# A change to a kernel

A Trainium2 kernel in raw Bass. Each change is traced through the code before it is run; then its result is given, and at the end why.

## The inputs

From the reference program:

~~~python
D_MODEL = 1024
BATCH = 1
SEQ = 256
DEPTH = 2
N_MIXERS = 2
N_MLSTM = (DEPTH + 1) // 2
N_HGRN = DEPTH // 2
CHUNK = 64
M_HEADS = 8
M_DV = D_MODEL // M_HEADS
M_DQK = M_DV // 2
M_QK = M_HEADS * M_DQK
M_V = M_HEADS * M_DV
M_PROJ = 2 * M_QK + 2 * M_V + 2 * M_HEADS
CONV_K = 4
IGATE_CAP = 15.0
HG_EXPAND = 128
HG_HEADS = D_MODEL // HG_EXPAND
HG_DK = HG_EXPAND
HG_DV = D_MODEL // HG_HEADS
HG_PROJ = 2 * HG_HEADS * HG_DK + 2 * D_MODEL
D_FF = 2816
N_EXPERTS = 8
TOP_K = 2
D_FF_EXPERT = D_FF // 2
EPS = 1e-6
NEG = -1e30
F_FLOOR = 1e-30
DEPTH_2 = 1
MEM_LEN = 256
MOBA_HEADS = 8
MOBA_HEAD_DIM = 64
MOBA_BLOCK = 256
MOBA_TOPK = 3
FOX_HEADS = 8
FOX_HEAD_DIM = 64
MEM_HEADS = 4
MEM_HEAD_DIM = 128
Q_BLOCK = 128
ROPE_THETA = 500000.0
ROPE_FRACTION_DIV = 4
N_BRANCHES = 3
D_FF_2 = ((-((-8 * D_MODEL) // 3)) + 255) // 256 * 256
NORM_EPS = 1e-6
MOBA_WIDTH = MOBA_HEADS * MOBA_HEAD_DIM
FOX_WIDTH = FOX_HEADS * FOX_HEAD_DIM
MEM_WIDTH = MEM_HEADS * MEM_HEAD_DIM
def setup_inputs(seed=0):
    out = dict(first_inputs(seed))
    for name, value in second_inputs(seed + 1).items():
        if name != "x":
            out[name + "_2"] = value
    return out
def setup_inputs(seed=0):
    import zlib
    import numpy as np
    out = dict(_drawn_inputs(seed))
    spreads = {}
    factors = {'norm1_w': 3.685,
     'norm2_w': 2.859,
     'm_i_bias': 8.0,
     'm_conv_b': 8.0,
     'm_norm_w': 6.537,
     'h_norm_w': 4.588,
     'g_q_moba_2': 4.199,
     'g_k_moba_2': 5.651,
     'g_q_fox_2': 4.697,
     'g_k_fox_2': 4.615,
     'g_q_mem_2': 8.0,
     'g_k_mem_2': 8.0,
     'g_mem_2': 5.847,
     'b_forget_2': 32.272}
    for name, (base, spread) in spreads.items():
        noise = np.random.default_rng([zlib.crc32(name.encode()), seed]).standard_normal(out[name].shape)
        drawn = base * np.exp(spread * noise) if base else spread * noise
        out[name] = jnp.asarray(drawn.astype(out[name].dtype))
    for name, factor in factors.items():
        out[name] = (out[name] * factor).astype(out[name].dtype)
    return out
~~~

## The kernel

This version passes the check below. Parts that the changes do not touch are left out, as marked.

~~~python
from contextlib import ExitStack
import numpy as np
import concourse.bass as bass
from concourse import mybir
SEQ, D = 256, 1024
KT = D // 128
TT = SEQ // 128
M_HEADS, M_DQK, M_DV = 8, 64, 128
M_QK, M_V = M_HEADS * M_DQK, M_HEADS * M_DV
H_HEADS, H_D = 8, 128
D_FF, N_EXPERTS = 2816, 8
D_GROUP = D_FF // 2
# ... lines 13 to 25 left out
C_ID, C_CAUSAL, C_CAUSALT, C_COS, C_SIN, C_FOX, C_RANK, C_LEVEL = 0, 128, 256, 384, 400, 416, 434, 448
C_COLS = C_LEVEL + (LEVELS + 1) * 128
BRANCHES = ((0, A_HEADS, A_D, True, False), (A_HEADS, A_HEADS, A_D, True, True),
            (2 * A_HEADS, C_HEADS, C_D, False, False))
# ... lines 30 to 37 stand in the diff
PAIR_ATT = PAIR_MOE + E_PAIRS * N_EXPERTS + 2 + 2 + 2 + 7 + 1 + 6
PAIR_FFN2 = PAIR_ATT + 12 + 2 + 2 + 2
HEAD_OF = tuple((b, h) for b, (_, n, _, _, _) in enumerate(BRANCHES) for h in range(n))
# ... lines 41 to 47 left out
ATT_UNITS = (gate_units(0) + gate_units(1) + gate_units(2)
# ... lines 49 to 52 left out
assert ATT_SLOTS == N_HEADS + 2 and len(ATT_UNITS) == ATT_INSIDE + 6
# ... lines 54 to 61 left out
    return 6 if u < ATT_INSIDE else (0, 2, 6)[(u - ATT_INSIDE) % 3]
FEATURE_TPS = (2, 4, 6, 8, 10, 12, 14, 16, 24, 26)
# ... lines 64 to 72 stand in the diff
    return 4 + h % 2
def t_bank_s(gh):
# ... lines 75 to 77 left out
def shape_constants():
# ... lines 79 to 86 left out
    ang = np.arange(SEQ, dtype=np.float32)[:, None] * inv.astype(np.float32)[None, :]
# ... lines 88 to 102 left out
def build(nc, t, out):
# ... lines 104 to 106 left out
    with ctx:
# ... lines 108 to 116 left out
        AF = sb("AF", [128, KT, SEQ])
        AH = sb("AH", [128, KT, SEQ], fr)
        AL = sb("AL", [128, KT, SEQ], fr)
        HH = sb("HH", [128, 12, SEQ], fr)
        HL = sb("HL", [128, 12, SEQ], fr)
        acc = sb("acc", [128, 3, UNIT])
        TS = sb("TS", [128, TT, D])
        GB = sb("GB", [128, 2, D])
        Z = sb("Z", [128, 10240])
        cst = sb("cst", [128, C_COLS])
        ones = sb("ones", [128, SEQ])
# ... lines 128 to 137 left out
        ident = cst[:, C_ID:C_ID + 128]
        ps = ctx.enter_context(nc.psum_tensor("ps", [128, 8, 512], fp))
# ... lines 140 to 160 left out
        w_used = sem("w_used")
        ada_used = sem("ada_used")
        ada_sum, gate_in = sem("ada_sum"), sem("gate_in")
        ps_free = sem("ps_free")
# ... lines 165 to 176 left out
        v_set = sem("v_set")
        col_tp, cols_set = sem("col_tp"), sem("cols_set")
# ... lines 179 to 184 left out
        head_out = sem("head_out")
# ... lines 186 to 217 left out
        gate_bias = [[GB[:, 0, :], GB[:, 1, :]], [Z[:, 5120:6144], Z[:, 8448:9472]]]
# ... lines 219 to 246 left out
        class Walk:
# ... lines 248 to 262 left out
            def next_pair(self):
                p, b = self.pair, self.pb
                self.pair, self.pb = p + 1, (b + 1) % 4
                return p, 2 * b
            def after_groups(self, n, pairs=8):
                w = Walk()
                w.slot, w.hl, w.pb, w.ada, w.depth = self.slot, self.hl, self.pb, self.ada, self.depth
                w.uses = [c + n * (18 // self.depth) for c in self.uses]
                w.unit, w.pair = self.unit + n * 18, self.pair + n * pairs
                w.hidden = self.hidden + (n * 6 if pairs == 8 else 0)
                w.free_at = {(w.slot + k) % w.depth: (w_lo, w.unit - w.depth + k + 1) for k in range(w.depth)}
                return w
# ... lines 275 to 280 left out
        def at_least(eng, s, v):
            if not isinstance(v, int) or v > 0:
                eng.wait_ge(s, v)
        block = ctx.enter_context(nc.Block())
        @block.sync
        def _(sp):
            w = Walk()
            def load(w, src, n, view):
                slot, _ = w.next_raw()
# ... lines 290 to 294 left out
            def t_unit(w, wm, c0, n):
                slot = load(w, wm[:, 0:KT, c0:c0 + n], KT * n, lambda r: r.rearrange("p (k n) -> p k n", k=KT))
                u, _ = w.next_unit()
                w.free_at[slot] = (w_lo, u + 1)
            def m_unit(w, wm, k0, nk, c0, n=512):
                slot = load(w, wm[:, k0:k0 + nk, c0:c0 + n], nk * n, lambda r: r.rearrange("p (k n) -> p k n", k=nk))
                u, _ = w.next_unit()
                w.free_at[slot] = (w_lo, u + 1)
            def ada_unit(w, layer, chunk, k):
                slot = load(w, ada_w[layer][k, :, chunk * UNIT:(chunk + 1) * UNIT], UNIT, lambda r: r)
                w.ada += 1
                w.free_at[slot] = (ada_used, w.ada)
# ... lines 307 to 332 left out
                ada_unit(w, 0, 0, k)
            units = [lambda c=c: t_unit(w, m_in, 256 * c, 256) for c in range(4)]
# ... lines 335 to 341 stand in the diff
                    units[taken]()
                    taken += 1
# ... lines 344 to 353 left out
            assert w.slot == 0
# ... lines 355 to 357 left out
            with sp.Fori(0, N_EXPERTS - 1) as e:
                v = w.after_groups(e)
# ... lines 360 to 362 left out
            w = w.after_groups(N_EXPERTS - 1)
# ... lines 364 to 373 left out
            for kind, b, c, k0 in ATT_UNITS:
                if kind == "g":
# ... lines 376 to 379 left out
            with sp.Fori(0, 2) as e:
                half(w.after_groups(e), ("w_gate_2", "w_up_2", "w_down_2"), e)
# ... lines 382 to 385 left out
        def _(pool):
            pool.memset(ones[:, :], 1.0).then_inc(ones_set, 1)
# ... lines 388 to 399 left out
        def _(act):
# ... lines 401 to 479 left out
            def expert_input(v, n, tiles):
                for q in range(2):
                    act.wait_ge(e_gather, n + q + 1)
                    _, bank = v.next_pair()
                    for k in range(4):
                        kk = 4 * q + k
                        c0 = SEQ * (k % 2)
# ... lines 487 to 490 left out
            def expert(v, e, tiles):
                first = v.unit - LEAD
                banks = [2 * ((v.pb + i) % 4) for i in range(E_PAIRS)]
# ... lines 494 to 503 left out
                for j in range(LEAD, 18 + LEAD):
# ... lines 505 to 507 left out
                    if j == 14:
                        v.pb = (v.pb + 9) % 4
# ... lines 510 to 531 left out
            for g in range(2):
                act.dma_start(gate_bias[0][g], t["ada_b"][0:1, D * (2 + 3 * g):D * (3 + 3 * g)].to_broadcast([128, D]))\
                   .then_inc(gate_in, 16)
            skip_raw(w, 8)
            def take(order):
                for kind in order:
                    if kind == "a":
                        skip_raw(w, 1)
                    else:
                        hi(w)
# ... lines 542 to 563 stand in the diff
                ins.then_inc(v_set, 1)
# ... lines 565 to 571 stand in the diff
                act.activation(og[:, :, 512 * c:512 * c + 512], ps[:, 6:8, :], ACT.Tanh, scale=0.5).then_inc(ogs_set, 1)
                act.wait_ge(ogs_set, c + 1)
                act.sem_inc(ps_free, 1)
            def squares_of(h):
                act.wait_ge(head_out, h + 1)
                for i in range(TT):
# ... lines 578 to 580 left out
                        ins.then_inc(sq_done, 1)
                    else:
# ... lines 583 to 590 stand in the diff
                    at_least(act, m_pt, h - 1)
                    bank = m_bank_s(h)
# ... lines 593 to 595 left out
                if slot == M_HEADS - 1:
                    root(8)
# ... lines 598 to 605 stand in the diff
            second_half(vec[:, V_MNORM:V_MNORM + 8])
            his(w, 2)
            for _ in range(LEAD):
# ... lines 609 to 613 left out
            for g in range(2):
                act.dma_start(gate_bias[1][g], t["ada_b"][1:2, D * (2 + 3 * g):D * (3 + 3 * g)].to_broadcast([128, D]))\
                   .then_inc(gate_in, 16)
            w.pair, w.pb = PAIR_FFN, PAIR_FFN % 4
            group(w, lambda j: skip_raw(w, 1), LEAD)
            for _ in range(LEAD):
# ... lines 620 to 645 left out
            for i in range(TT):
                act.wait_ge(head_out, M_HEADS + i + 1)
# ... lines 648 to 692 left out
            for j in range(7):
# ... lines 694 to 698 left out
                if j in NORM_BEHIND:
# ... lines 700 to 703 left out
                    act.activation(tok(GB[:, 0, :]), src, ACT.Square).then_inc(sq_done, 1)
                    root(2 * (512 // NORMED[n][2]))
            first_unit = w.unit - LEAD
            def exponential(gh):
                _, _, dh, causal, _ = BRANCHES[HEAD_OF[gh][0]]
# ... lines 709 to 717 left out
            def gate(u):
                _, b, c, _ = ATT_UNITS[u]
# ... lines 720 to 723 left out
                act.sem_inc(ps_free, 1)
# ... lines 725 to 738 left out
            w.pair, w.pb = PAIR_FFN2, PAIR_FFN2 % 4
# ... lines 740 to 743 left out
        def _(pe):
            w = Walk()
            stage = [0]
            def pair(w):
                p, bank = w.next_pair()
                at_least(pe, ps_free, p - 3)
                return bank
# ... lines 751 to 759 left out
            def t_unit(w, bank, n=256):
# ... lines 761 to 764 left out
                for f in range(n // 128):
                    for k in range(KT):
                        if k % 4 == 0:
                            input_half(k // 4)
                        ins = three(ps[:, bank, SEQ * f:SEQ * (f + 1)], wh[:, k, 128 * f:128 * (f + 1)],
                                    wl[:, k, 128 * f:128 * (f + 1)], AH[:, k, :], AL[:, k, :], k == 0, k == KT - 1)
                ins.then_inc(w_used, 1)
            def m_unit(w, bank, k0, nk, kts, sh=AH, sl=AL, s0=0, n=512, tiles=TT):
                u, h = w.next_unit()
                if sh is AH:
# ... lines 775 to 785 left out
            def m_matrix(w, chunks, kts=KT, sh=AH, sl=AL, s0=0):
                for _ in range(chunks):
# ... lines 788 to 795 stand in the diff
                    for k in range(4):
                        for i in range(TT):
                            ins = pe.transpose(ps[:, bank + k // 2, SEQ * (k % 2) + 128 * i:SEQ * (k % 2) + 128 * (i + 1)],
                                               TS[:, i, 512 * q + 128 * k:512 * q + 128 * (k + 1)], ident)
                    ins.then_inc(tp_done, 1)
# ... lines 801 to 805 left out
            def ada_cols(bank, c0, chunk, n0, n):
                for f in range(n):
                    ins = pe.matmul(ps[:, bank, c0 + f:c0 + f + 1], acc[:, chunk, n0 + 128 * f:n0 + 128 * (f + 1)],
                                    ones[:, 0:1], start=True, stop=True)
                return ins
            def ada_rows(bank, chunk, n0):
                for c in range(2):
                    ins = pe.matmul(ps[:, bank + c, :], ones[:, 0:128], acc[:, chunk, n0 + 512 * c:n0 + 512 * (c + 1)],
                                    start=True, stop=True)
                return ins
            def ada_gates(w, which):
                for g in which:
                    bank = pair(w)
                    if g == 1:
                        ada_cols(bank, 0, 1, 1024, 8)
                        ada_cols(bank, 8, 2, 0, 8).then_inc(ada_sum, 1)
                    else:
                        ada_rows(bank, 1 + g // 2, 512 * g).then_inc(ada_sum, 1)
            def group(w):
                done = w.hidden
                for c, (_, n) in enumerate(COLS):
# ... lines 827 to 836 left out
            def gather(w, tiles):
                for q in range(2):
                    bank = pair(w)
                    for k in range(4):
                        for i in range(TT):
                            ins = pe.matmul(ps[:, bank + k // 2, SEQ * (k % 2):SEQ * (k % 2) + 128 * tiles],
# ... lines 843 to 845 left out
            def expert(w, e, tiles):
                def hidden_tp(bank, c):
                    pe.wait_ge(e_prod, 3 * e + c + 1)
                    for b in range(E_COLS[c][1] // 128):
                        for j in range(tiles):
                            c0 = SEQ * (b % 2) + 128 * j
                            ins = pe.transpose(ps[:, bank + b // 2, c0:c0 + 128],
                                               e_hid[:, c % 2, j, 128 * b:128 * (b + 1)], ident)
                    ins.then_inc(e_tp, 1)
                bank = pair(w)
                for i in range(TT):
                    for j in range(tiles):
                        ins = pe.transpose(ps[:, bank, SEQ * j + 128 * i:SEQ * j + 128 * (i + 1)],
                                           chosen[:, i, 128 * j:128 * (j + 1)], ident)
                ins.then_inc(place_tp, 1)
                pe.wait_ge(e_in, e + 1)
                for c, (_, n) in enumerate(E_COLS):
                    for _ in range(2):
# ... lines 864 to 892 left out
            pe.transpose(ps[:, bank, 0:128], TS[:, 1, 0:128], ident)
            pe.transpose(ps[:, bank + 1, 0:96], TS[0:96, 1, 128:256], cst[0:96, C_ID:C_ID + 96]).then_inc(rows_t, 1)
# ... lines 895 to 902 stand in the diff
            t_unit(w, bank)
            pe.wait_ge(small_in, 15 * 16)
            for k in range(KT):
                ins = pe.matmul(ps[0:40, gate_bank, 0:SEQ], wsm[:, k, 0:40], AF[:, k, :], start=k == 0, stop=k == KT - 1)
# ... lines 907 to 920 left out
            def m_scores(h):
                bank = m_bank_s(h)
                at_least(pe, m_pt, h - 1)
# ... lines 924 to 934 left out
            def m_values(h):
                bank = m_bank_o(h)
                at_least(pe, head_out, h - 1)
# ... lines 938 to 943 left out
            def m_gate_half(n):
                c, k0, i = n // 4, 4 * (n // 2 % 2), n % 2
# ... lines 946 to 952 stand in the diff
                    u, h_ = w.unit - 1, (w.hl - 1) % N_HL
                wh = whi[:, h_, :].rearrange("p (k n) -> p k n", k=4)
                wl = wlo[:, h_, :].rearrange("p (k n) -> p k n", k=4)
                for k in range(4):
                    kk = k0 + k
                    ins = three(ps[:, 6 + i, :], AH[:, kk, 128 * i:128 * (i + 1)], AL[:, kk, 128 * i:128 * (i + 1)],
                                wh[:, k, :], wl[:, k, :], kk == 0, kk == KT - 1)
                if i:
                    ins.then_inc(w_used, 1)
# ... lines 962 to 1001 stand in the diff
                group(w)
            pe.wait_ge(ada_used, 48)
# ... lines 1004 to 1010 stand in the diff
                t_unit(w, bank)
# ... lines 1012 to 1030 left out
            for i in range(TT):
                bank = pair(w)
                if i == 0:
                    pe.wait_ge(ps_free, w.pair - 1)
                for h in range(H_HEADS):
                    o = ps[:, bank + h // 4, 128 * (h % 4):128 * (h % 4) + 128]
                    ins = pe.matmul(o, at[:, 2 * h + i, :], hv[:, i, 128 * h:128 * h + 128], start=True, stop=i == 0)
# ... lines 1038 to 1047 stand in the diff
                for k in range(KT):
                    ins = pe.matmul(ps[:, bank, 8 * i:8 * i + 8], AF[:, k, 128 * i:128 * (i + 1)], wsm[:, k, 40:48],
# ... lines 1050 to 1053 left out
            for i in range(TT):
                if i:
                    pe.matmul(ps[:, bank, 8:16], ones[:, 0:128], oh[:, 0, 0, :], start=True, stop=False)
                pe.matmul(ps[:, bank, 8 * i:8 * i + 8], upto, oh[:, 0, i, :], start=i == 0, stop=True)
            for i in range(TT):
                ins = pe.matmul(ps[:, bank, 16:24], ones[:, 0:128], oh[:, 0, i, :], start=i == 0, stop=i == TT - 1)
            ins.then_inc(small_mm, 1)
            pe.wait_ge(crowd_set, 1)
            crowd = pe.value_load(crowded[0:1, 0:1], min_val=0, max_val=1)
# ... lines 1063 to 1068 stand in the diff
            with pe.If(crowd > 0):
                experts(TT)
# ... lines 1071 to 1081 stand in the diff
                pe.wait_ge(qk_ready, n + 1)
                bank = pair(w)
                for k in range(4):
                    for i in range(TT):
                        ins = pe.transpose(ps[:, bank + k // 2, SEQ * (k % 2) + 128 * i:SEQ * (k % 2) + 128 * (i + 1)],
                                           src[:, i, 128 * k:128 * (k + 1)], ident)
                ins.then_inc(tp_done, 1)
            for j in range(7):
                m_matrix(w, 1)
                if j == 0:
                    bank = pair(w)
                    for k in range(KT):
                        ins = pe.matmul(ps[0:40, bank, 0:SEQ], wsm[:, k, 48:88], AF[:, k, :], start=k == 0, stop=k == KT - 1)
# ... lines 1095 to 1100 stand in the diff
            pe.wait_ge(ps_free, w.pair)
            def scores(gh):
                b, h = HEAD_OF[gh]
                _, _, dh, causal, fox = BRANCHES[b]
# ... lines 1105 to 1108 left out
                at_least(pe, t_exp, gh - 1)
# ... lines 1110 to 1121 left out
            def prob_transposes(gh):
                causal = BRANCHES[HEAD_OF[gh][0]][3]
                bank = t_bank_s(gh) + 1
                at_least(pe, t_pt, gh - 1)
# ... lines 1126 to 1128 left out
                for c_in, c_out in cuts:
                    ins = pe.transpose(ps[:, bank, c_out:c_out + 128], p[:, c_in:c_in + 128], ident)
                ins.then_inc(t_tp, 1)
            def head_values(gh):
                b, h = HEAD_OF[gh]
                _, _, dh, causal, _ = BRANCHES[b]
                ro = dh * (h % (128 // dh))
                bank = t_bank_o(OUT_OF[gh])
                if ro == 0:
                    at_least(pe, t_y, OUT_OF[gh] - 1)
# ... lines 1139 to 1147 left out
            def stream_half(u, i):
                kind, b, c, k0 = ATT_UNITS[u]
                if i == 0:
                    if kind == "b":
                        pe.wait_ge(t_y, 4 * b + 4)
                    if k0 == 0:
                        p, _ = w.next_pair()
                        pe.wait_ge(ps_free, p if u < ATT_INSIDE else p - 2)
# ... lines 1156 to 1159 left out
                sh, sl, s0, kts = (AH, AL, k0, KT) if kind == "g" else (HH, HL, 4 * b, 4)
# ... lines 1161 to 1176 left out
                    head_values(slot - 2)
            for u in range(ATT_INSIDE, len(ATT_UNITS)):
# ... lines 1179 to 1184 stand in the diff
                for k in range(4):
                    for i in range(TT):
# ... lines 1187 to 1196 stand in the diff
                group(w.after_groups(e))
        @block.vector
        def _(dve):
# ... lines 1200 to 1207 left out
            def free(w, ins):
                w.next_pair()
                ins.then_inc(ps_free, 1)
                dve.wait_ge(ps_free, w.pair)
            def bank_of(w):
                return 2 * w.pb
            def lo(w, n=UNIT):
                s, _ = w.next_raw()
# ... lines 1216 to 1219 left out
            def los(w, k):
                for _ in range(k):
                    lo(w)
            def ada_unit(w, layer, chunk, k):
                s, full = w.next_raw()
                at_least(dve, ada_used, w.ada)
# ... lines 1226 to 1228 left out
                else:
                    ins = dve.scalar_tensor_tensor(acc[:, chunk, :], raw_at[s], cond[:, k:k + 1], acc[:, chunk, :],
                                                   ALU.mult, ALU.add)
                ins.then_inc(ada_used, 1)
                w.ada += 1
            def root(n, width, c0=0):
                m, y, s = ms[:, c0:c0 + n], rs[:, c0:c0 + n], nt[:, c0:c0 + n]
                link(dve.tensor_scalar(m, ss[:, c0:c0 + n], 1.0 / width, EPS, ALU.mult, ALU.add))
# ... lines 1237 to 1241 left out
                link(dve.tensor_scalar(s, s, -0.5, 1.5, ALU.mult, ALU.add))
# ... lines 1243 to 1252 left out
            def to_features(w, scale=None, shift=None, split=True, factor=1.0):
                for q in range(2):
                    counts["tp"] += 1
                    if q:
# ... lines 1257 to 1260 left out
                        dve.sem_inc(ps_free, 1)
# ... lines 1262 to 1267 left out
                    bank = bank_of(w)
                    for k in range(4):
                        kk = 4 * q + k
                        src = ps[:, bank + k // 2, SEQ * (k % 2):SEQ * (k % 2) + SEQ]
                        if scale is None:
                            ins = dve.tensor_scalar(AF[:, kk, :], src, factor, None, ALU.mult)
                        elif shift is None:
                            ins = dve.tensor_scalar(AF[:, kk, :], src, scale[:, kk:kk + 1], None, ALU.mult)
                        else:
                            ins = dve.tensor_scalar(AF[:, kk, :], src, scale[:, kk:kk + 1], shift[:, kk:kk + 1],
                                                    ALU.mult, ALU.add)
                    free(w, ins)
# ... lines 1280 to 1290 left out
            def norm_scale(scale_cols, norm_cols):
                link(dve.scalar_tensor_tensor(scl, scale_cols, 1.0, norm_cols, ALU.add, ALU.mult))
# ... lines 1293 to 1303 left out
            def out_matrix(w, n_ready, ahead):
                first = w.unit - LEAD
                for c in range(2):
# ... lines 1307 to 1311 left out
                    bank = bank_of(w)
                    cut = slice(512 * c, 512 * c + 512)
                    tmp = tok(flatA[:, 1024 * c:1024 * c + 1024])
                    for i in range(TT):
                        ins = dve.tensor_tensor(tmp[:, i, :], ps[:, bank + i, :], GB[:, 0, cut], ALU.mult)
                    free(w, ins)
                    ins = dve.tensor_tensor(X[:, :, cut], X[:, :, cut], tmp, ALU.add)
                both(ins, x_ready, n_ready)
            def columns(w, m0, layer, f0):
                bank = bank_of(w)
# ... lines 1322 to 1327 stand in the diff
                    if g == 1:
# ... lines 1329 to 1337 stand in the diff
                n = 2 * COLS[c][1]
                free(w, dve.tensor_tensor(hid[:, c % 2, 0:n], sil[:, c % 2, 0:n], ps[:, bank + 1, 0:n], ALU.mult))
                hh = HH[:, 2 * c:2 * c + n // SEQ, :].rearrange("p k t -> p (k t)")
                hl = HL[:, 2 * c:2 * c + n // SEQ, :].rearrange("p k t -> p (k t)")
                link(dve.tensor_copy(hh, hid[:, c % 2, 0:n]))
                dve.tensor_tensor(hl, hid[:, c % 2, 0:n], hh.bitcast(fp), ALU.subtract).then_inc(hid_done, 1)
            def evac_d(w, first_unit, c):
                dve.wait_ge(w_used, first_unit + 12 + 3 * (c + 1))
                bank = bank_of(w)
                cut = slice(512 * c, 512 * c + 512)
                for i in range(TT):
                    ins = dve.scalar_tensor_tensor(Y[:, i, cut], ps[:, bank + i, :], gcur[:, i:i + 1], Y[:, i, cut],
                                                   ALU.mult, ALU.add)
                free(w, ins)
# ... lines 1352 to 1386 left out
            free(w, dve.tensor_copy(adab[:, :], ps[:, 1, 0:96]))
# ... lines 1388 to 1395 left out
            dve.tensor_copy(identb[:, :], ident)
            dve.tensor_copy(maskb[:, :, :], cst[:, C_CAUSAL:C_CAUSAL + 256].rearrange("p (a n) -> p a n", a=2))\
               .then_inc(consts_set, 1)
            def take(order):
                for kind in order:
                    if kind == "a":
                        ada_unit(w, 0, w.ada // 8, w.ada % 8)
                    else:
                        lo(w)
            take(M_BEFORE[0:1])
            dve.wait_ge(ada_sum, 1)
            columns(w, 0, 0, 0)
            norm_scale(mod[:, 1, :], vec[:, V_NORM1:V_NORM1 + 8])
            dve.sem_inc(mod_set, 1)
# ... lines 1410 to 1422 stand in the diff
            link(dve.scalar_tensor_tensor(rows[:, 5, :], rows[:, 0, :], 15.0, rows[:, 2, :], ALU.mult, ALU.subtract))
            link(dve.tensor_tensor_scan(rows[:, 6, :], ones[0:8, :], rows[:, 5, :], 0.0, ALU.mult, ALU.max))
            dve.tensor_tensor(rows[:, 7, :], rows[:, 2, :], rows[:, 6, :], ALU.add).then_inc(g_vec, 1)
            take(M_BEFORE[6:7])
            def convolve(q):
                dve.wait_ge(w_used, 2 * q + 2)
                bank = bank_of(w)
                for tap in range(CONV_K):
                    for k in range(4):
                        kk = 4 * q + k
                        x_ = ps[:, bank + k // 2, SEQ * (k % 2):SEQ * (k % 2) + SEQ - tap]
                        wc = vec[:, V_CONVW + 8 * (CONV_K - 1 - tap) + kk:V_CONVW + 8 * (CONV_K - 1 - tap) + kk + 1]
                        if tap == 0:
                            ins = dve.tensor_scalar(qk[:, kk, :], x_, wc, vec[:, V_CONVB + kk:V_CONVB + kk + 1],
                                                    ALU.mult, ALU.add)
                        else:
                            ins = dve.scalar_tensor_tensor(qk[:, kk, tap:], x_, wc, qk[:, kk, tap:], ALU.mult, ALU.add)
                    if tap < CONV_K - 1:
                        link(ins)
                free(w, ins)
                dve.sem_inc(conv_done, 1)
            convolve(0)
            take(M_BEFORE[7:9])
            convolve(1)
            take(M_BEFORE[9:11])
            w.next_pair()
            dve.wait_ge(col_tp, 1)
            bank = bank_of(w)
            both(dve.tensor_copy(col[:, 48:80], ps[:, bank, 0:32]), cols_set, 1)
            w.next_pair()
            dve.sem_inc(ps_free, 1)
            take(M_BEFORE[11:])
            w.next_pair()
            def m_weights(h):
                dve.wait_ge(m_exp, h + 1)
                at_least(dve, m_o, h - 1)
                dve.scalar_tensor_tensor(pt[:, h % 2, :], ps[:, m_bank_s(h) + 1, 0:384], M_DQK ** -0.5, em[:, h % 2, :],
                                         ALU.mult, ALU.mult).then_inc(m_pt, 1)
            def m_divide(h):
# ... lines 1462 to 1470 left out
                both(ins, head_out, h + 1)
            def gate_heads(c):
                dve.wait_ge(ogs_set, c + 1)
                cut = slice(512 * c, 512 * c + 512)
                link(dve.scalar_tensor_tensor(og[:, :, cut], og[:, :, cut], 1.0, TS[:, :, cut], ALU.add, ALU.mult))
# ... lines 1476 to 1485 left out
            for slot in range(M_HEADS + 1):
                if slot >= 2:
                    m_divide(slot - 2)
                if slot < M_HEADS:
                    m_weights(slot)
                if slot == 6:
                    gate_heads(0)
                if slot == M_HEADS - 1:
# ... lines 1494 to 1510 stand in the diff
            out_matrix(w, 1, ffn_start)
# ... lines 1512 to 1518 left out
            def add_layer(n_ready, gate_row=None, s=x_ready):
                if gate_row is not None:
# ... lines 1521 to 1523 left out
                both(dve.tensor_tensor(X[:, :, :], X[:, :, :], Y, ALU.add), s, n_ready)
            add_layer(2, GB[:, 1, :])
            dve.wait_ge(ada_sum, 5)
            columns(w, 0, 1, 0)
            ada_gates(w, 6, 1, (0, 1, 2))
# ... lines 1529 to 1534 left out
            for q in range(4):
                los(w, 2)
                dve.wait_ge(w_used, first_unit + 2 * q + 2)
                bank = bank_of(w)
                dst = (hq if q < 2 else hk)[:, 1024 * (q % 2):1024 * (q % 2) + 1024]
                free(w, dve.tensor_copy(dst.rearrange("p (b n) -> p b n", b=2), ps[:, bank:bank + 2, :]))
                if q % 2:
                    dve.sem_inc(h_raw, 1)
            for c in range(4):
                los(w, 2)
                dve.wait_ge(w_used, first_unit + 8 + 2 * c + 2)
                bank = bank_of(w)
                dst = (hv if c < 2 else og)[:, :, 512 * (c % 2):512 * (c % 2) + 512]
                free(w, dve.tensor_copy(dst, ps[:, bank:bank + 2, :]))
                if c == 0:
# ... lines 1550 to 1553 left out
                    link(dve.tensor_scalar(lbc[:, 8:16], lbc[:, 0:8], -1.0, 1.0, ALU.mult, ALU.add))
                    for k in range(KT):
                        cut = slice(SEQ * k, SEQ * (k + 1))
                        dve.tensor_scalar(hk[:, cut], hk[:, cut], lbc[:, 8 + k:9 + k], None, ALU.mult)
                        ins = dve.tensor_scalar(flatA[:, cut], flatA[:, cut], lbc[:, 8 + k:9 + k], lbc[:, k:k + 1],
                                                ALU.mult, ALU.add)
# ... lines 1560 to 1613 left out
            for i in range(TT):
# ... lines 1615 to 1617 left out
                dve.sem_inc(head_out, 1)
# ... lines 1619 to 1666 left out
            def expert_low(v, n, tiles):
                dve.wait_ge(e_high, n)
                dve.sem_inc(ps_free, 2)
# ... lines 1670 to 1672 left out
            def expert(v, e, tiles):
                first = v.unit - LEAD
                def product(c):
                    dve.wait_ge(e_silu, 3 * e + c + 1)
                    dve.wait_ge(w_used, first + 4 * c + 4)
                    _, _ = v.next_pair()
# ... lines 1679 to 1684 left out
                    dve.sem_inc(ps_free, 2)
                def split(c):
# ... lines 1687 to 1695 left out
                    dve.sem_inc(ps_free, 1)
                for j in range(LEAD, 18 + LEAD):
# ... lines 1698 to 1717 left out
                    if j == 17:
                        dve.wait_ge(e_set, 2 * e + 1)
                        dve.sem_inc(ps_free, 1)
                        v.next_pair()
                dve.wait_ge(e_set, 2 * e + 2)
                dve.sem_inc(ps_free, 1)
                v.next_pair()
                for c in range(2):
# ... lines 1726 to 1733 left out
                    else:
                        ins.then_inc(ps_free, 1)
# ... lines 1736 to 1742 left out
            def experts(tiles):
                base = steps[0]
                with dve.Fori(0, N_EXPERTS) as e:
                    steps[0] = base + e * LINKS
                    dve.wait_ge(ps_free, w.pair + e * E_PAIRS)
# ... lines 1748 to 1756 left out
            dve.wait_ge(ps_free, w.pair)
# ... lines 1758 to 1821 left out
            def copy_block(n):
                b, which = NORMED[n][3:5]
# ... lines 1824 to 1858 left out
            def score_max(gh):
                _, _, dh, causal, _ = BRANCHES[HEAD_OF[gh][0]]
# ... lines 1861 to 1869 left out
            def split_values(gh):
# ... lines 1871 to 1875 left out
                dve.tensor_tensor(hl, ps[:, bank, 0:SEQ], hh.bitcast(fp), ALU.subtract).then_inc(t_y, 1)
            def merge(u):
                _, b, c, _ = ATT_UNITS[u]
# ... lines 1879 to 1886 left out
            def finish(u):
                kind, _, _, k0 = ATT_UNITS[u]
# ... lines 1889 to 1946 left out
~~~

## The check

Each version is built for the chip and then run in the instruction-level simulator with its race detector on. The run must end, and the outputs must be finite and agree with the reference within bounds. A version can fail by a data race, a semaphore race, a deadlock, NaN or inf, wrong values, a read of memory that it has not written, or a refusal by the build. The simulator fills memory that was never written with NaN and refuses most reads of bytes that still belong to an earlier tile. The race detector takes semaphore waits and drains, with what follows from them, as order. Queue order serves between TensorE's matmuls and transposes, except in the row-tile case below; on another engine it does not order a compute instruction's write after an earlier compute instruction's read, whatever the distance. It also counts as data races, when nothing orders them, two engines on one PSUM bank and 32-partition quadrant, reads included; two matmuls from different row tiles of one tiling mode into one bank and quadrant; and two Pool instructions in which different Q7 cores both read or both write the same 16 partitions, the cores being counted from each operand's start partition. A wait on an engine's compute instruction covers its earlier compute instructions. Most reads of SBUF or PSUM bytes last written under another tensor's name are refused, padding included.

## Change 1, to the kernel above

~~~diff
--- before.py
+++ after.py
@@ -30,8 +30,8 @@
 NORMED = ((0, 0, A_D, 0, 0, 0), (1, A_D, A_D, 0, 1, 1), (None, 4 * A_D + C_D, C_D, 2, 1, 2),
           (3, 2 * A_D, A_D, 1, 0, 3), (4, 3 * A_D, A_D, 1, 1, 4), (6, 4 * A_D, C_D, 2, 0, 6))
 NORM_BEHIND = {entry[5]: n for n, entry in enumerate(NORMED)}
-PAIR_HEADS = 2 + 2 + 1 + 2 + 2 + 1 + 2
-PAIR_FFN = PAIR_HEADS + 2 + 3 + 2 + 2
+PAIR_HEADS = 2 + 2 + 1 + 2 + 2 + 1 + 2 + 1
+PAIR_FFN = PAIR_HEADS + 2 + 2 + 2 + 2
 PAIR_LEVELS = PAIR_FFN + 16 + 4 + 2 + 4 + 4
 PAIR_MOE = PAIR_LEVELS + 2 * LEVELS + 3 + 2 + 2 + 2 + 2 + 1 + 1 + 2
 E_PAIRS = 16
@@ -64,9 +64,12 @@
 FEATURE_PAIRS = (3, PAIR_HEADS + 1, PAIR_FFN - 1, PAIR_FFN + 16 + 4 + 1, PAIR_LEVELS + 2 * LEVELS + 3 + 2 + 1,
                  PAIR_MOE - 5, PAIR_MOE + E_PAIRS * N_EXPERTS + 1, PAIR_MOE + E_PAIRS * N_EXPERTS + 2 + 2 + 1,
                  PAIR_FFN2 - 5, PAIR_FFN2 - 1)
-M_BEFORE = "wwawawwawwawawaw"
-M_SLOTS = ("a", "aw", "aa", "aw", "a", "aw", "a", "aw", "a")
-assert (M_BEFORE + "".join(M_SLOTS)).count("a") == 16 and (M_BEFORE + "".join(M_SLOTS)).count("w") == 14
+M_BEFORE = "wwaawwwwwwawawaa"
+M_SLOTS = ("a", "aw", "aw", "a", "aw", "a", "aw", "", "")
+M_AFTER = "aaa"
+M_HALVES = ((0, 1), (2,), (3,), (4,), (5,), (6,), (7,), ())
+M_STREAM = M_BEFORE + "".join(M_SLOTS) + M_AFTER
+assert M_STREAM.count("a") == 16 and M_STREAM.count("w") == 14
 def m_bank_s(h):
     return 2 * (h % 2)
 def m_bank_o(h):
@@ -335,7 +338,7 @@
             units += [lambda m=m: m_unit(w, m_in, 4 * (m % 2), 4, 2 * M_QK + 512 * (m // 2)) for m in range(8)]
             units += [lambda m=m: m_unit(w, m_out, 4 * (m % 2), 4, 512 * (m // 2)) for m in range(4)]
             taken = 0
-            for kind in M_BEFORE + "".join(M_SLOTS):
+            for kind in M_STREAM:
                 if kind == "a":
                     ada_unit(w, 0, w.ada // 8, w.ada % 8)
                 else:
@@ -542,22 +545,22 @@
             take(M_BEFORE[0:1])
             act.wait_ge(mod_set, 1)
             second_half(scl, mod[:, 0, :])
-            take(M_BEFORE[1:4])
+            take(M_BEFORE[1:5])
             act.wait_ge(g_vec, 1)
             act.activation(rows[:, 0, :], rows[:, 0, :], ACT.Tanh, bias=bias8[0:8, 2:3], scale=1.0 / 15.0)
             link(act.activation(rows[:, 3, :], rows[:, 2, :], ACT.Exp, scale=-1.0))
             act.activation(rows[:, 3, :], rows[:, 3, :], ACT.Ln, bias=1.0).then_inc(g_act, 1)
-            take(M_BEFORE[4:6])
+            take(M_BEFORE[5:7])
             act.wait_ge(g_vec, 2)
             act.activation(rows[:, 7, :], rows[:, 7, :], ACT.Exp, scale=-1.0).then_inc(g_act, 1)
-            take(M_BEFORE[6:7])
+            take(M_BEFORE[7:9])
             for q in range(2):
                 act.wait_ge(conv_done, q + 1)
                 act.activation(qk[:, 4 * q:4 * q + 4, :], qk[:, 4 * q:4 * q + 4, :], ACT.Silu).then_inc(qk_silu, 1)
-                take(M_BEFORE[7 + 2 * q:9 + 2 * q])
+                take(M_BEFORE[9 + 2 * q:11 + 2 * q])
             def values_out(c):
                 act.wait_ge(w_used, 6 + 2 * c)
-                bank = 2 * ((PAIR_HEADS - 5 + 2 * c) % 4)
+                bank = 2 * ((PAIR_HEADS - 6 + 2 * c) % 4)
                 for i in range(TT):
                     ins = act.activation(vx[:, i, 4 * c:4 * c + 4, 0:128],
                                          ps[:, bank + i, :].rearrange("p (h n) -> p h n", h=4), ACT.Copy)
@@ -565,7 +568,7 @@
                 act.wait_ge(v_set, c + 1)
                 act.sem_inc(ps_free, 1)
             values_out(0)
-            take(M_BEFORE[11:])
+            take(M_BEFORE[13:])
             values_out(1)
             def output_gate(c):
                 act.wait_ge(w_used, 10 + 2 * c)
@@ -583,8 +586,8 @@
                         link(ins)
             act.wait_ge(cols_set, 1)
             for slot in range(M_HEADS + 1):
-                if slot == 4:
-                    output_gate(0)
+                if slot in (3, 7):
+                    output_gate(slot // 4)
                 if slot < M_HEADS:
                     h = slot
                     act.wait_ge(m_sc, h + 1)
@@ -598,8 +601,7 @@
                 take(M_SLOTS[slot])
                 if slot >= 3:
                     squares_of(slot - 3)
-                if slot == M_HEADS - 1:
-                    output_gate(1)
+            take(M_AFTER)
             squares_of(M_HEADS - 2)
             squares_of(M_HEADS - 1)
             root(8, 8)
@@ -788,8 +790,15 @@
                     bank = pair(w)
                     for k0 in range(0, kts, 4):
                         m_unit(w, bank, k0, 4, kts, sh, sl, s0)
-            def transposes(w):
+            def keep_busy(w, n, bank=None):
+                if bank is None:
+                    at_least(pe, ps_free, w.pair - 3)
+                    bank = 2 * w.pb
+                for _ in range(n):
+                    pe.matmul(ps[:, bank, 0:SEQ], ident, ones[:, :], start=True, stop=True)
+            def transposes(w, before=0):
                 stage[0] += 1
+                keep_busy(w, before)
                 pe.wait_ge(ts_ready, stage[0])
                 for q in range(2):
                     bank = pair(w)
@@ -895,8 +904,11 @@
             ada_bank = pair(w)
             transposes(w)
             pe.wait_ge(ones_set, 1)
+            pe.wait_ge(ada_used, 6)
+            keep_busy(w, 8)
             pe.wait_ge(ada_used, 8)
             ada_cols(ada_bank, 0, 0, 0, 16).then_inc(ada_sum, 1)
+            keep_busy(w, 7)
             new_input()
             gate_bank = pair(w)
             bank = pair(w)
@@ -946,7 +958,8 @@
                 if i == 0:
                     if k0 == 0:
                         p, _ = w.next_pair()
-                        pe.wait_ge(ps_free, p)
+                        if c:
+                            pe.wait_ge(ps_free, p)
                     u, h_ = w.next_unit()
                     pe.wait_ge(w_lo, u + 1)
                 else:
@@ -962,40 +975,44 @@
             pe.wait_ge(consts_set, 1)
             pe.wait_ge(qk_silu, 2)
             pe.wait_ge(cols_set, 1)
-            pe.wait_ge(ps_free, w.pair - 1)
+            pe.wait_ge(v_set, 1)
             for slot in range(M_HEADS + 1):
                 if slot == 1:
                     pe.wait_ge(v_set, 2)
                 if slot < M_HEADS:
                     m_scores(slot)
-                    m_gate_half(slot)
+                    for n in M_HALVES[slot]:
+                        m_gate_half(n)
+                if slot == M_HEADS - 1:
+                    p, _ = w.next_pair()
+                    pe.wait_ge(ps_free, p)
+                    pe.wait_ge(ada_used, 16)
+                    ada_rows(6, 1, 0).then_inc(ada_sum, 1)
                 if slot >= 1:
                     m_values(slot - 1)
-            pe.wait_ge(ps_free, w.pair)
+            assert w.pair == PAIR_HEADS
             stage[0] += 1
             for q in range(2):
+                bank = pair(w)
                 if q:
+                    keep_busy(w, 6, 0)
                     pe.wait_ge(ts_ready, stage[0])
                 else:
                     pe.wait_ge(hn_half, 1)
-                bank = pair(w)
                 for k in range(4):
                     for i in range(TT):
                         ins = pe.transpose(ps[:, bank + k // 2, SEQ * (k % 2) + 128 * i:SEQ * (k % 2) + 128 * (i + 1)],
                                            TS[:, i, 512 * q + 128 * k:512 * q + 128 * (k + 1)], ident)
                 ins.then_inc(tp_done, 1)
-                if q == 0:
-                    pe.wait_ge(ada_used, 24)
-                    pe.wait_ge(head_out, M_HEADS)
-                    late = w.after_groups(0)
-                    late.pair, late.pb = w.pair + 1, (w.pb + 1) % 4
-                    ada_gates(late, (0, 1))
-            w.next_pair(), w.next_pair()
+            pe.wait_ge(ps_free, PAIR_HEADS)
+            keep_busy(w, 5)
             new_input()
             m_matrix(w, 1)
-            ada_gates(w, (2,))
+            pe.wait_ge(ada_used, 24)
+            ada_gates(w, (1, 2))
             m_matrix(w, 1)
-            transposes(w)
+            transposes(w, 17)
+            keep_busy(w, 4)
             new_input()
             assert w.pair == PAIR_FFN
             for e in range(2):
@@ -1004,7 +1021,8 @@
             bank = pair(w)
             ada_cols(bank, 0, 0, 0, 16).then_inc(ada_sum, 1)
             ada_gates(w, (0, 1, 2))
-            transposes(w)
+            transposes(w, 8)
+            keep_busy(w, 4)
             new_input()
             for _ in range(4):
                 bank = pair(w)
@@ -1038,10 +1056,12 @@
                     if i:
                         ins = pe.matmul(o, ax[:, h, :], hv[:, 0, 128 * h:128 * h + 128], start=False, stop=True)
                 ins.then_inc(h_o, 1)
-            transposes(w)
+            transposes(w, 20)
+            keep_busy(w, 4)
             new_input()
             m_matrix(w, 2)
-            transposes(w)
+            transposes(w, 16)
+            keep_busy(w, 4)
             new_input(whole=True)
             bank = pair(w)
             for i in range(TT):
@@ -1063,6 +1083,7 @@
             pe.wait_ge(pick_set, 1)
             gather(w, TT)
             assert w.pair == PAIR_MOE
+            keep_busy(w, 11)
             def experts(tiles):
                 with pe.Fori(0, N_EXPERTS) as e:
                     expert(w.after_groups(e, E_PAIRS), e, tiles)
@@ -1071,11 +1092,13 @@
             with pe.Else():
                 experts(1)
             w = w.after_groups(N_EXPERTS, E_PAIRS)
-            transposes(w)
+            transposes(w, 8)
+            keep_busy(w, 4)
             new_input()
             m_matrix(w, 2)
             stage[0] += 1
             transposes(w)
+            keep_busy(w, 11)
             new_input()
             def qk_transposes(n):
                 src = mkv[:, 0] if NORMED[n][0] is None else qkv[:, NORMED[n][0]]
@@ -1095,6 +1118,7 @@
                     ins.then_inc(small_mm, 1)
                 if j - 1 in NORM_BEHIND:
                     qk_transposes(NORM_BEHIND[j - 1])
+            keep_busy(w, 14)
             qk_transposes(len(NORMED) - 1)
             pe.wait_ge(qk_set, 6)
             pe.wait_ge(fox_set, 1)
@@ -1179,6 +1203,7 @@
                 for i in range(TT):
                     stream_half(u, i)
             pe.wait_ge(ps_free, w.pair)
+            keep_busy(w, 3)
             pe.wait_ge(ts_ready, 10)
             for q in range(2):
                 bank = pair(w)
@@ -1187,10 +1212,12 @@
                         ins = pe.transpose(ps[:, bank + k // 2, SEQ * (k % 2) + 128 * i:SEQ * (k % 2) + 128 * (i + 1)],
                                            TS[:, i, 512 * q + 128 * k:512 * q + 128 * (k + 1)], ident)
                 ins.then_inc(tp_done, 1)
+            keep_busy(w, 3)
             new_input()
             m_matrix(w, 2)
             stage[0] = 10
-            transposes(w)
+            transposes(w, 15)
+            keep_busy(w, 8)
             new_input(whole=True)
             assert w.pair == PAIR_FFN2 and w.pb == PAIR_FFN2 % 4
             with pe.Fori(0, 2) as e:
@@ -1322,6 +1349,9 @@
                 free(w, dve.tensor_tensor(mod[:, m0:m0 + 2, :], ps[:, bank, 0:16].rearrange("p (a k) -> p a k", a=2),
                                           adab[:, 48 * layer + f0:48 * layer + f0 + 16].rearrange("p (a k) -> p a k", a=2),
                                           ALU.add))
+            def gate_rows(layer, which, bank):
+                return dve.tensor_tensor(GB[:, which, :].rearrange("p (b n) -> p b n", b=2), ps[:, bank:bank + 2, :],
+                                         gate_bias[layer][which].rearrange("p (b n) -> p b n", b=2), ALU.add)
             def ada_gates(w, n, layer, which):
                 for g in which:
                     dve.wait_ge(ada_sum, n + g)
@@ -1329,9 +1359,7 @@
                         columns(w, 2, layer, 24)
                         continue
                     dve.wait_ge(gate_in, 32 * (layer + 1))
-                    bank = bank_of(w)
-                    free(w, dve.tensor_tensor(GB[:, g // 2, :].rearrange("p (b n) -> p b n", b=2), ps[:, bank:bank + 2, :],
-                                              gate_bias[layer][g // 2].rearrange("p (b n) -> p b n", b=2), ALU.add))
+                    free(w, gate_rows(layer, g // 2, bank_of(w)))
             def evac_t(w, c, done):
                 dve.wait_ge(silu_done, done + c + 1)
                 bank = bank_of(w)
@@ -1410,13 +1438,13 @@
             to_features(w, scl, mod[:, 0, :])
             dve.wait_ge(small_in, 15 * 16)
             link(dve.tensor_scalar(bias8[0:8, 2:3], bias8[0:8, 0:1], 1.0 / 15.0, None, ALU.mult))
-            take(M_BEFORE[1:3])
+            take(M_BEFORE[1:4])
             dve.wait_ge(small_mm, 1)
             bank = bank_of(w)
             dve.tensor_copy(rows[:, 0, :], ps[0:8, bank, 0:SEQ])
             free(w, dve.tensor_scalar(rows[:, 1, :], ps[32:40, bank, 0:SEQ], bias8[32:40, 1:2], None, ALU.add))
             dve.scalar_tensor_tensor(rows[:, 2, :], rows[:, 1, :], -1.0, rows[:, 1, :], ALU.mult, ALU.max).then_inc(g_vec, 1)
-            take(M_BEFORE[3:6])
+            take(M_BEFORE[4:6])
             dve.wait_ge(g_act, 1)
             link(dve.scalar_tensor_tensor(rows[:, 4, :], rows[:, 1, :], 0.0, rows[:, 3, :], ALU.min, ALU.subtract))
             link(dve.tensor_tensor_scan(rows[:, 2, :], ones[0:8, :], rows[:, 4, :], 0.0, ALU.mult, ALU.add))
@@ -1494,17 +1522,20 @@
                     norm_heads(0).then_inc(hn_half, 1)
                 take(M_SLOTS[slot])
             w.next_pair(), w.next_pair()
+            dve.wait_ge(ada_sum, 2)
+            dve.wait_ge(gate_in, 32)
+            free(w, gate_rows(0, 0, 6))
             m_divide(M_HEADS - 1)
             dve.sem_inc(heads_done, 1)
             gate_heads(1)
             counts["ts"] += 1
             norm_heads(1).then_inc(ts_ready, 1)
             to_features(w, vec[:, V_MNORM:V_MNORM + 8])
-            ada_gates(w, 2, 0, (0, 1))
+            take(M_AFTER)
             def ffn_ada(e, j):
                 ada_unit(w, 1, (12 * e + j) // 8, (12 * e + j) % 8)
             def ffn_start():
-                ada_gates(w, 2, 0, (2,))
+                ada_gates(w, 2, 0, (1, 2))
                 lo(w)
                 ffn_ada(0, 0)
                 lo(w)
~~~

### Trace

1. Hunks in order.
- Constants: `PAIR_HEADS` 12 to 13, and `PAIR_FFN` adds 8 instead of 9.
- `M_BEFORE` and `M_SLOTS` are rewritten; `M_AFTER`, `M_HALVES` and `M_STREAM` are new. The loader walks `M_STREAM`.
- ACT: the `take` cuts move, the `values_out` bank formula changes, and `output_gate` moves to slots 3 and 7.
- PE: `keep_busy` writes `ps[:, bank, 0:SEQ]` from `ident` and `ones` in many places. The gate halves are redistributed, two `ps_free` waits are dropped, and `ada_rows(6, 1, 0)` moves into slot 7.
- DVE: `gate_rows` is split out and called on bank 6 before `m_divide(M_HEADS - 1)`. `ada_gates` now takes (1, 2), and `take(M_AFTER)` is added.

2. Does the stream balance?
- `M_BEFORE` = wwaawwwwwwawawaa has 10 w and 6 a.
- The slots give a, aw, aw, a, aw, a, aw: 7 a and 4 w. `M_AFTER` adds 3 a. The totals are 16 a and 14 w, as the assert asks.
- ACT cuts are [0:1], [1:5], [5:7], [7:9], [9:11], [11:13], [13:]. DVE cuts are [0:1], [1:4], [4:6], [6:7], [7:9], [9:11], [11:]. Both are contiguous and miss nothing.

3. Pair numbers, from DVE. Pair 0 is the `adab` copy, 1 `columns`, 2-3 `to_features`, 4 the small matmul, 5-6 convolve, 7 values 0, 8 col, 9 values 1, 10-11 the gates, and 12 the new gate row.
- So `PAIR_HEADS` = 13. `values_out` uses 2*((7+2c)%4), which is banks 6 and 2, the same as before.
- After the heads come 13-14 transposes, 15 out, 16-17 gates, 18 out and 19-20 transposes, which gives 21. `PAIR_FFN` is 13+8 = 21, the old value, so the later constants do not move.
- `FEATURE_PAIRS` gives 14 for the head transposes, which is their second pair.

4. The dropped waits: can a head matmul overwrite a bank still being read?
- Slot 0 scores use banks 0-1, last held by pair 8. `pe.wait_ge(cols_set, 1)` covers that read.
- Gate halves 0 and 1 use banks 6 and 7, last read by `values_out(0)`. `pe.wait_ge(v_set, 1)` follows that ACT read.
- Slot 1 scores use banks 2-3, read by `values_out(1)`. `v_set` 2 is awaited first.
- `m_values(0)` uses bank 4, from convolve pair 6. `qk_silu` 2 comes after `conv_done` 2.
Each dropped wait therefore has a narrower one in its place.

5. Gate halves. n=0,1 take unit 8, n=2,3 unit 9, n=4,5 unit 10 and n=6,7 unit 11. Units 8 and 9 are split in `M_BEFORE`, 10 in slot 1 and 11 in slot 2.
- n=4 runs in PE slot 3 and waits `ps_free` 11. The increment comes from `output_gate(0)` at the start of ACT slot 3, which needs `w_used` 10, and n=3 raised that in PE slot 2. No cycle.
- `output_gate(1)` needs `w_used` 12, from n=7 in PE slot 6. ACT reaches slot 7 after `squares_of(3)`, which needs DVE `m_divide(3)` in slot 5 and PE `m_values(3)` in slot 4.
- Bank 6 accumulates n=0, 2 and bank 7 n=1, 3, with start only at kk == 0. The sums hold.

6. Can the split of units hang? The value of `N_HL` is in left-out lines, so the tight case 2 is tried. `hi` of unit 6 before `conv_done` 1 needs unit 4 used. DVE does `lo` of unit 4 in [6:7] before `convolve(0)`, and pair 7 on PE needs only `ps_free` 4. Unit 12 in slot 4 needs unit 10 used, by n=5 in PE slot 4. Unit 13 in slot 6 needs unit 11 used, by n=7 in PE slot 6. Even this case runs through.

7. The moved gate row.
- PE slot 7 waits `ps_free` 12, which is pairs 0-11 including ACT's read of banks 6-7. It then waits `ada_used` 16.
- Chunk 1 is complete after 8 + 6 + slot 0 + slot 1 = 16. DVE gets there in slot 1.
- DVE waits `ada_sum` 2 and `gate_in` 32, reads banks 6-7, adds into `GB[:, 0, :]` and frees pair 12. That wait is for 13, with 13 increments made.
- The bias was DMAed into GB earlier, so it is valid; the first printed reader of the row is `out_matrix`.
- PE `ada_gates(w, (1, 2))` waits `ada_used` 24. DVE reaches 24 in `take(M_AFTER)`, after `to_features` and before `out_matrix`; nothing there waits on those gates. `ada_sum` 3 and 4 match 2 + g.

8. The head transposes.
- q=0 is pair 13, banks 2-3. Head 7's scores were there, and `m_values(7)` has used `pt`, made after ACT's and DVE's reads.
- `keep_busy(w, 6, 0)` writes bank 0, last read for head 6, whose `pt` PE has already consumed.
- q=1 is pair 14, banks 4-5, which DVE's divides read. The transposes stay behind `ts_ready`, raised after `m_divide(7)`; the filler correctly names bank 0, not bank 4.
- `keep_busy(w, 5)` then writes bank 6 (pair 15) after `ps_free` 13, so after `gate_rows`.

9. `keep_busy` in general. It waits `w.pair - 3` on `ps_free` and writes `2 * w.pb`, as the next `pair` would. `ident` was used by earlier transposes, and `ones` is covered by `ones_set`. Both operands are fp32 with a 256-column output in one bank, which is legal. It uses start=True and is followed by full overwrites or a fresh start. TensorE writes land in issue order, as the Trainium skill's PSUM page states, so filler and transposes into one bank need no wait between them.

10. Is the count enough where the filler precedes `ts_ready`?
- First site: pair 4 waits 1, bank 0, freed with the `adab` copy. Any other reader of bank 0 lies in left-out lines.
- Before pair 19: `ps_free` 16, with pairs 13 to 18 freed by DVE in order.
- Before pair 41: 38, bank of pair 37, `columns` on DVE.
- HGRN: PE already waited `w.pair - 1` at the first output pair, so every older pair is free.
- After the experts: the bank and count are those the next expert's first `pair` would use.
- After attention: `pe.wait_ge(ps_free, w.pair)` stands before it, and the last out units waited `t_y` 12.

11. The weakest site is `keep_busy(w, 14)` before the last `qk_transposes`. The 14 pairs there run m0, small, m1, T0, ... T3 (9), m5 (10), T4, m6, T5 (13). The filler needs pair 9 free and waits for 10 increments. If ACT freed m5 and DVE freed T3, the count might be met early. The evacuating lines are left out; the DVE `free` helper serialises its own increments, so nothing printed shows a fault.

12. Weighing. Counts, banks, unit order and gate sums agree. The riskiest new access is `ada_rows(6, 1, 0)` into banks 6-7, closed by `pe.wait_ge(ps_free, p)` with p = 12. A residual risk is a PSUM race from a filler placed ahead of a stronger wait, at step 11. The forecast is that the version passes.

Verdict before the run: it passes the check (chance of passing: 77 in 100).

### Result

The version passed the check. It also gave the right result on a Trainium2 chip.

## Why change 1 passed

A near version failed with a data race:

~~~text
PsumBankConflict: PSUM bank conflict (core 0): Activation READ(ps) and the earlier PE WRITE(ps) both use PSUM bank 0, partitions 0-31, and nothing orders them: the earlier instruction is PE instruction #301 and engine Activation is only synchronized with PE instructions through #297.
Prior Instruction I-2320 :  PE Matmult out=[dt.float32@ps_set+24:[[4096, 128], [1, 8]]] in=[dt.float32@cst_set:[[1472, 8], [1, 8]], dt.float32@Z_set+9856:[[10240, 8], [1, 128]]] start_tensor_calc=True stop_tensor_calc=True is_transpose=True tile_size=(32, 128) tile_position=(0, 0)  update:S[col_tp]++1
[cut]
~~~

From that version to this one:

~~~diff
--- before.py
+++ after.py
@@ -561,5 +561,5 @@
             def values_out(c):
                 act.wait_ge(w_used, 6 + 2 * c)
-                bank = 2 * ((PAIR_HEADS - 5 + 2 * c) % 4)
+                bank = 2 * ((PAIR_HEADS - 6 + 2 * c) % 4)
                 for i in range(TT):
                     ins = act.activation(vx[:, i, 4 * c:4 * c + 4, 0:128],
@@ -791,8 +791,10 @@
                     for k0 in range(0, kts, 4):
                         m_unit(w, bank, k0, 4, kts, sh, sl, s0)
-            def keep_busy(w, n):
-                at_least(pe, ps_free, w.pair - 3)
+            def keep_busy(w, n, bank=None):
+                if bank is None:
+                    at_least(pe, ps_free, w.pair - 3)
+                    bank = 2 * w.pb
                 for _ in range(n):
-                    pe.matmul(ps[:, 2 * w.pb, 0:SEQ], ident, ones[:, :], start=True, stop=True)
+                    pe.matmul(ps[:, bank, 0:SEQ], ident, ones[:, :], start=True, stop=True)
             def transposes(w, before=0):
                 stage[0] += 1
@@ -957,5 +959,6 @@
                     if k0 == 0:
                         p, _ = w.next_pair()
-                        pe.wait_ge(ps_free, p)
+                        if c:
+                            pe.wait_ge(ps_free, p)
                     u, h_ = w.next_unit()
                     pe.wait_ge(w_lo, u + 1)
@@ -973,5 +976,5 @@
             pe.wait_ge(qk_silu, 2)
             pe.wait_ge(cols_set, 1)
-            pe.wait_ge(ps_free, w.pair - 1)
+            pe.wait_ge(v_set, 1)
             for slot in range(M_HEADS + 1):
                 if slot == 1:
@@ -993,5 +996,5 @@
                 bank = pair(w)
                 if q:
-                    keep_busy(w, 6)
+                    keep_busy(w, 6, 0)
                     pe.wait_ge(ts_ready, stage[0])
                 else:
~~~

It holds because `values_out` follows the new pair count: `bank = 2 * ((PAIR_HEADS - 6 + 2 * c) % 4)`. With `PAIR_HEADS` at 13 the values' pairs are 7 and 9, so ACT reads banks 6-7 and 2-3, where the value matmuls wrote.

The near version kept `PAIR_HEADS - 5`. It gives 2*(8 % 4) = bank 0 and 2*(10 % 4) = bank 4. Pair 8, the transposes that raise `col_tp`, owns bank 0. ACT waits only for `w_used` 6, which the value matmuls raise before those transposes. The message fits: an Activation read of bank 0 against the PE write that updates `col_tp`, with ACT ordered only through PE #297 and the write at #301. ACT would also have copied the wrong bank (the message does not show this).

The deciding rule, that two engines on one PSUM bank and quadrant need an order, stands in the check and in the Trainium skill's PSUM page, which reports the collision as a hardware error.

A second likely fault of the near version, which the message does not show: `keep_busy(w, 6)` follows `pair(w)`, so it writes bank 6 after `ps_free` 12, while `gate_rows(0, 0, 6)` frees that bank with the 13th increment. `keep_busy(w, 6, 0)` avoids it.

The trace in hindsight. The forecast was right. Step 3 decided it: pairs 7 and 9, so banks 6 and 2, recounted and correct.

Step 8 is right that the filler names bank 0, but it weighs that choice only against bank 4 and misses the default. After `pair(w)` the walk stands at pair 15, so the default would be bank 6 behind `ps_free` 12. The danger avoided is `gate_rows` reading bank 6.

Steps 6, 10 and 11 rest partly on left-out lines: `N_HL`, other readers of bank 0, and the evacuations of the projection pairs. The pass settles step 11's doubt for the simulated order: no race was reported there. The chip run was correct too.

To carry over. When a change inserts a pair into a rotating PSUM sequence, recompute every bank derived from the total by a fixed offset. For filler matmuls, check which pair last held the default bank and whether the awaited count includes its release.
